# A change to a kernel

A Trainium2 kernel in Tile for eight cores. Each change is traced through the code before it is run; then its result is given, and at the end why.

## The inputs

From the reference program:

~~~python
D_MODEL = 1024
BATCH = 1
SEQ = 1024
DEPTH = 1
N_META = 16
CHUNK = 64
PAD_FRONT = CHUNK - N_META
N_BRANCH = 3
BRANCH_WIDTH = D_MODEL
NORM_EPS = 1e-6
DT_MIN = 0.001
DT_MAX = 0.1
SSD_HEAD_DIM = 64
SSD_HEADS = BRANCH_WIDTH // SSD_HEAD_DIM
SSD_WIDTH = SSD_HEADS * SSD_HEAD_DIM
SSD_GROUPS = 2
SSD_STATE = 128
SSD_CONV = 4
SSD_XBC = SSD_WIDTH + 2 * SSD_GROUPS * SSD_STATE
SC_WIDTH = BRANCH_WIDTH
SC_CONV = 3
DN_HEAD_DIM = 128
DN_HEADS = BRANCH_WIDTH // DN_HEAD_DIM
DN_WIDTH = DN_HEADS * DN_HEAD_DIM
DN_CONV = 4
IN_SIZES = (
    SSD_WIDTH,
    SSD_XBC,
    SSD_HEADS,
    SC_WIDTH,
    SC_WIDTH,
    SC_WIDTH,
    SC_WIDTH,
    3 * DN_WIDTH,
    DN_WIDTH,
    DN_HEADS,
    DN_HEADS,
    N_BRANCH * D_MODEL,
)
IN_WIDTH = sum(IN_SIZES)
kernel_name = "hybrid_ssd_shortconv_gdn_block"
_first_inputs = setup_float32
_narrow_inputs = setup_float32
~~~

The reference program's inputs, by name, type and shape, before any split over the cores:

~~~text
x: bfloat16 [1, 1024, 1024]
meta_tokens: bfloat16 [16, 1024]
norm_pre: bfloat16 [1, 1024]
norm_post: bfloat16 [1, 1024]
w_in: bfloat16 [1, 1024, 13856]
ssd_conv_w: bfloat16 [1, 4, 1536]
ssd_conv_b: bfloat16 [1, 1536]
ssd_dt_bias: bfloat16 [1, 16]
ssd_a_log: bfloat16 [1, 16]
ssd_d: bfloat16 [1, 16]
ssd_norm: bfloat16 [1, 1024]
sc_conv_w: bfloat16 [1, 3, 1024]
dn_conv_w: bfloat16 [1, 4, 3072]
dn_dt_bias: bfloat16 [1, 8]
dn_a_log: bfloat16 [1, 8]
dn_norm: bfloat16 [1, 128]
w_branch: bfloat16 [1, 3, 1024, 1024]
w_out: bfloat16 [1, 1024, 1024]
~~~

## The kernel

This version passes the check below. Parts that the changes do not touch are left out, as marked.

~~~python
import ml_dtypes
import numpy as np
from concourse import bass, mybir
F32 = mybir.dt.float32
BF = mybir.dt.bfloat16
ACT = mybir.ActivationFunctionType
OP = mybir.AluOpType
GROUPS = [list(range(8))]
C = 104
NC_ = 5
PT = C * NC_
OWN = PT // 8
OH = OWN + 3
HB = 4 * OWN
D = 1024
EPS = 1e-6
NCH = 2 * NC_
LEVELS = [1, 2, 4, 8, 16, 32, 64]
OFF = dict(z=0, x=1024, B=2048, C=2304, dt=2560, scb=2576, scc=3600, sch=4624, scg=5648,
           q=6672, k=7696, v=8720, dnz=9744, b=10768, a=10776, gate=10784)
def input_shard_spec():
    return {}
# ... lines 23 to 26 left out
    lev = []
    for b in LEVELS:
        same = (s // (2 * b)) == (l // (2 * b))
        lev.append((same & ((s // b) % 2 == 1) & ((l // b) % 2 == 0)) | (s == l))
    lev = np.stack(lev, axis=1).astype(np.float32)
# ... lines 32 to 37 left out
def kernel(tc, ins, outs):
# ... lines 39 to 53 left out
    with tc.sbuf_pool(name="big", bufs=1) as big, tc.sbuf_pool(name="cst", bufs=1) as cst, \
            tc.sbuf_pool(name="wk", bufs=2) as wk, \
            tc.psum_pool(name="psA", bufs=1) as psA, tc.psum_pool(name="psG", bufs=4) as psG:
        def ctile(shape, dt, name):
            return cst.tile(shape, dt, name=name)
        def pg(shape, dt=F32):
            return psG.tile(shape, dt, name="g", tag="g")
        XG, WB0, WB1, WB2, WO, SM = 16384, 33024, 49408, 65792, 82176, 98560
        def btile(shape, dt, name, off):
            return big.tile(shape, dt, name=name, offset=off)
# ... lines 64 to 85 left out
        slots = {nm: 2048 * i for i, nm in enumerate(("k", "q", "v", "x", "scc", "sch", "dnz", "z"))}
        slots.update({nm: 2048 * i for i, nm in enumerate(("scb", "scg", "g0", "g1"))})
        def load_w(nm, col, after=None):
            wt[nm] = wg2 if nm == "g2" else btile([128, 8, 128], BF, f"w_{nm}", slots[nm])
            if after is not None:
                nc.vector.tensor_copy(wt[nm][:, 0, 0:1], after)
            nc.sync.dma_start(out=wt[nm][:], in_=w_in[0, :, bass.ds(col, 128)].rearrange("(k p) c -> p k c", p=128))
# ... lines 93 to 100 left out
        CW = ("q", "k", "v", "x", "s")
# ... lines 102 to 131 left out
        post = {"k": kq[:, 0, :], "q": kq[:, 1, :]}
        for nm in ("v", "x", "B", "C"):
            post[nm] = ctile([128, 2 * PT], BF, f"p_{nm}")[:]
        rsm = ctile([OWN, 8, 2, 4], F32, "rsm")
        def pview(nm, p):
            return post[nm][:, p * PT:(p + 1) * PT].rearrange("p (r t) -> p r t", r=8)
# ... lines 138 to 142 left out
        def gather(p):
            cc.remote_dma_broadcast_einops(xg[p][:].rearrange("p r k t -> p r (k t)"),
                                           xs[p][:].rearrange("p k t -> p (k t)"),
                                           remote_sem=cc.sems[p], repeat="R p c -> S p R c")
            cc.wait_inc(cc.sems[p], 16, acquire=[xg[p][:]])
        for p in range(2):
            xn = btile([OH, D], BF, f"xn{p}", WO + 4096 + 2048 * p)
            ss = wk.tile([OH, 1], F32, name="ssx", tag="ssx")
            nc.scalar.activation(xn[:], xo[p][:], ACT.Square, accum_out=ss[:])
            nc.vector.tensor_scalar(ss[:], ss[:], 1.0 / D, EPS, OP.mult, OP.add)
            rs = wk.tile([OH, 1], F32, name="rsx", tag="rsx")
# ... lines 154 to 184 left out
        for hf in range(2):
# ... lines 186 to 194 left out
        for n in range(4):
            for k in range(5):
                if n < 2:
                    nc.scalar.activation(dgb[:, n, k, :], ident[:], ACT.Copy, scale=cwbf[:, n, k:k + 1])
        def own_bc(p):
            ps = pg([128, 4, OH])
            for n in range(4):
                for k in range(8):
                    nc.tensor.matmul(ps[:, n, :], lhsT=wbc[:, k, 128 * n:128 * n + 128], rhs=xc[p][:, k, :],
                                     start=k == 0, stop=k == 7, skip_group_check=True)
            hb_ = btile([128, 4, OH], BF, f"bch{p}", WB2 + 15104)
            nc.scalar.activation(hb_[:], ps[:], ACT.Copy)
            def second():
                pc = pg([128, 4, OWN])
                for n in range(4):
                    for k in range(5):
                        nc.tensor.matmul(pc[:, n, :], lhsT=dgb[:, n, k, :], rhs=hb_[:, n, k:k + OWN] if k < 4 else ones[:, 0:OWN],
                                         start=k == 0, stop=k == 4, skip_group_check=True)
                th = btile([128, 4, OWN], BF, f"bct{p}", WB2 + 15648)
                nc.scalar.activation(th[:], pc[:], ACT.Tanh)
                inc = 0
                for i, nm in enumerate(("B", "C")):
                    snd = btile([128, 2, 4, OWN], BF, f"s{nm}{p}", WB2 + 8192 + 1056 * (2 * p + i))
                    for q in range(2):
                        nc.vector.scalar_tensor_tensor(snd[:, q], th[:, 2 * i + q, :].unsqueeze(1).to_broadcast([128, 4, OWN]),
                                                       1.0, pc[:, 2 * i + q, :].unsqueeze(1).to_broadcast([128, 4, OWN]),
                                                       OP.add, OP.mult)
                    inc += cc.remote_dma_broadcast_einops(pview(nm, p), snd[:].rearrange("p a b t -> p (a b t)"),
                                                          remote_sem=cc.sems[8 + p], rearrange="R p (S t) -> S p R t")
                cc.wait_inc(cc.sems[8 + p], inc, acquire=[pview(nm, p) for nm in ("B", "C")])
            return second
        taps = dict(q=4, k=4, v=4, x=5, s=3)
        cwf = ctile([128, 5, 8], F32, "cwf")
        dg = {}
        def diag(names):
            n0, n1 = 0, len(names)
            pcw = pg([128, 5, 8], BF)
            for n in range(n0, n1):
# ... lines 233 to 249 left out
        m2 = ctile([C, 2, C], BF, "m2")
        lev = ctile([C, len(LEVELS), C], BF, "lev")
        sel = ctile([96, 30], BF, "sel")
        tri = ctile([C, C], F32, "tri")
# ... lines 254 to 257 left out
        nc.sync.dma_start(out=m2[:], in_=t_m2[:, :, :])
        nc.sync.dma_start(out=lev[:], in_=t_lev[:, :, :])
        bias3 = ctile([128, 3], BF, "bias3")
        alog3 = ctile([128, 3], BF, "alog3")
        for t, sname, dname in ((bias3, "ssd_dt_bias", "dn_dt_bias"), (alog3, "ssd_a_log", "dn_a_log")):
            nc.sync.dma_start(out=t[:, 0:2], in_=ins[sname][0:1, bass.ds(pid * 2, 2)].to_broadcast([128, 2]))
            nc.sync.dma_start(out=t[:, 2:3], in_=ins[dname][0:1, bass.ds(pid, 1)].to_broadcast([128, 1]))
        dvec = ctile([128, 1], BF, "dvec")
        for h in range(2):
            nc.sync.dma_start(out=dvec[64 * h:64 * h + 64, :],
                              in_=ins["ssd_d"][0:1, bass.ds(pid * 2 + h, 1)].to_broadcast([64, 1]))
        nc.sync.dma_start(out=snw[:], in_=ins["ssd_norm"][0].rearrange("(r p) -> p r", p=128))
        nc.sync.dma_start(out=dnw[:], in_=ins["dn_norm"][0].rearrange("(p a) -> p a", a=1))
        for nm in ("dnz", "scc", "sch"):
            load_w(nm, pid * 128 + OFF[nm])
        wb = [None] * 3
        def load_big(nm, src, off):
            t = btile([128, 8, D], BF, nm, off)
            for hf in range(4):
                nc.gpsimd.tensor_copy(t[:, 2 * hf, 0:1], post["x"][:, 0:1])
                nc.sync.dma_start(out=t[:, 2 * hf:2 * hf + 2, :],
                                  in_=src[256 * hf:256 * hf + 256, :].rearrange("(k p) c -> p k c", p=128))
            return t
        def load_wb(n, off):
            wb[n] = load_big(f"wb{n}", ins["w_branch"][0, n], off)
        turn = [0]
        def pair(shape=(128, HB)):
            turn[0] ^= 1
            return [psA.tile(list(shape), F32, name="pa", tag=f"pa{turn[0]}{h}") for h in range(2)]
        def proj(nm, p):
            ps = pair()
            w = wt[nm]
            for k in range(8):
                for h in range(2):
                    nc.tensor.matmul(ps[h][:], lhsT=w[:, k, :], rhs=xg[p][:, 4 * h:4 * h + 4, k, :],
                                     start=k == 0, stop=k == 7)
            return ps
        hist = {}
        halo = {}
        def evac(nm, ps, fill_):
            hl = 2 if nm == "s" else 3
            t = wk.tile([128, 3 + PT], BF, name="hist", tag="hist", bufs=3)
            if nm not in halo:
                halo[nm] = ctile([128, 3], BF, f"halo_{nm}")
                nc.vector.memset(t[:, 0:hl], 0.0)
                last = True
            else:
                nc.vector.tensor_copy(t[:, 0:hl], halo[nm][:, 0:hl])
                last = False
            for h in range(2):
                fill_(t[:, hl + h * HB:hl + h * HB + HB], ps[h], h)
            if last:
                nc.vector.tensor_copy(halo[nm][:, 0:hl], t[:, PT:PT + hl])
            return t
        def conv(nm, t):
            hl = 2 if nm == "s" else 3
            ps = pair()
            kk = taps[nm]
            for k in range(kk):
                for h in range(2):
                    nc.tensor.matmul(ps[h][:], lhsT=dg[nm][:, k, :], rhs=t[:, h * HB + k:h * HB + k + HB] if k <= hl else ones[:],
                                     start=k == 0, stop=k == kk - 1)
            return ps
        def silu(o, ps, scale):
            th = wk.tile([128, HB], BF, name="th", tag="th", bufs=3)
            nc.scalar.activation(th[:], ps[:], ACT.Tanh, scale=scale)
            nc.vector.scalar_tensor_tensor(o, th[:], 1.0, ps[:], OP.add, OP.mult)
        def convproj(nm, p):
            ps = proj(nm, p)
            hs = evac(nm, ps, lambda o, q, h: nc.scalar.activation(o, q[:], ACT.Copy))
            def second():
                pc = conv(nm, hs)
                for h in range(2):
                    t0 = p * PT + h * HB
                    silu(post[nm][:, t0:t0 + HB], pc[h], 1.0)
            return second
        zz = {}
        def zproj(nm, p):
            ps = proj(nm, p)
            zz[nm] = wk.tile([128, PT], BF, name=f"zz_{nm}", tag=f"zz_{nm}", bufs=1)
            for h in range(2):
                silu(zz[nm][:, h * HB:h * HB + HB], ps[h], 0.5)
        yb = {nm: [ctile([128, PT], BF, f"y_{nm}{p}") for p in range(2)] for nm in ("ssd", "dn")}
        gs = [None, None]
        def newgs(p):
            gs[p] = wk.tile([128, 8, 4, OWN], BF, name="gs", tag="gs", bufs=1)
        def gates(n, p):
            ps = proj(f"g{n}", p)
            for h in range(2):
                nc.scalar.activation(gs[p][:, 4 * h:4 * h + 4, n, :], ps[h][:].rearrange("p (r t) -> p r t", t=OWN),
                                     ACT.Tanh, scale=0.5)
        def scproj(p):
            csb, bsb, hs = [], [], []
            def scc():
                ps = proj("scc", p)
                for h in range(2):
                    t = wk.tile([128, HB], BF, name="csb", tag="csb")
                    nc.scalar.activation(t[:], ps[h][:], ACT.Copy)
                    csb.append(t)
            def sch():
                ps = proj("sch", p)
                hs.append(evac("s", ps, lambda o, q, h: nc.vector.tensor_tensor(o, q[:], csb[h][:], OP.mult)))
            def scb():
                ps = proj("scb", p)
                for h in range(2):
                    t = wk.tile([128, HB], BF, name="bsb", tag="bsb")
                    nc.scalar.activation(t[:], ps[h][:], ACT.Copy)
                    bsb.append(t)
            def scs():
                pc = conv("s", hs[0])
                for h in range(2):
                    nc.vector.tensor_tensor(csb[h][:], pc[h][:], bsb[h][:], OP.mult)
            def scg():
                ps = proj("scg", p)
                for h in range(2):
                    silu(bsb[h][:], ps[h], 0.5)
                    nc.gpsimd.tensor_tensor(gs[p][:, 4 * h:4 * h + 4, 3, :],
                                            csb[h][:].rearrange("p (r t) -> p r t", t=OWN),
                                            bsb[h][:].rearrange("p (r t) -> p r t", t=OWN), OP.mult)
            return [scc, sch, scb, scs, scg]
        rkk = [ctile([C, NC_, 2], F32, f"rkk{p}") for p in range(2)]
        nrm = [ctile([C, NC_, 2], F32, f"nrm{p}") for p in range(2)]
        s2 = [ctile([C, NC_, 2], F32, f"s2{p}") for p in range(2)]
        br = [ctile([C, NC_], F32, f"br{p}") for p in range(2)]
        br2 = [ctile([C, NC_], F32, f"br2{p}") for p in range(2)]
        ek = [ctile([C, NC_], F32, f"ek{p}") for p in range(2)]
        ec = [ctile([C, NC_], F32, f"ec{p}") for p in range(2)]
        dt2 = [ctile([C, NC_, 2], F32, f"dt2{p}") for p in range(2)]
        def prep(p):
            tl = slice(p * PT, (p + 1) * PT)
            sq = btile([128, 2, PT], BF, f"sq{p}", SM + 4160)
            nc.vector.tensor_tensor(sq[:], kq[:, :, tl], kq[:, :, tl], OP.mult)
            ps = pg([C, NC_, 2])
            for c in range(NC_):
                t0 = c * C
                for i in range(2):
                    nc.tensor.matmul(ps[:, c, i:i + 1], lhsT=sq[:, i, t0:t0 + C], rhs=onesb[:, 0:1],
                                     start=True, stop=True, skip_group_check=True)
            nc.vector.tensor_scalar(s2[p][:], ps[:], EPS, None, OP.add)
            s2f = s2[p][:].rearrange("p c i -> p (c i)")
            nc.gpsimd.tensor_tensor(rkk[p][:].rearrange("p c i -> p (c i)"), s2f, mhalf[0:C, 0, 0:10], OP.pow)
            nc.vector.tensor_tensor(nrm[p][:], s2[p][:], rkk[p][:], OP.mult)
        def prep_b(p):
            cs = slice(p * NC_, (p + 1) * NC_)
            rk = rkk[p][:, :, 0]
            nc.gpsimd.tensor_tensor(br[p][:], beta[:, cs], rk, OP.mult)
            nc.gpsimd.tensor_tensor(br2[p][:], br[p][:], rk, OP.mult)
            nc.gpsimd.tensor_tensor(ek[p][:], erem[:, cs, 2], rk, OP.mult)
            nc.vector.tensor_scalar(ec[p][:], s2[p][:, :, 1], 512.0 * EPS, None, OP.mult)
            nc.gpsimd.tensor_copy(dt2[p][:], sp[:, cs, 0:2])
        S = {}
        st = {}
        def chunk_prep(p, c):
            g = p * NC_ + c
            t0 = g * C
            tl = slice(t0, t0 + C)
            d = st[g] = {}
            pt = pg([C, 4, 128], BF)
            for i, nm in enumerate(("k", "v", "x", "B")):
                tr = nc.tensor.transpose(pt[:, i, :], post[nm][:, tl], ident[:])
                if i == 0:
                    mark[0] = tr
            R2 = wk.tile([C, 256], BF, name="R2", tag="R2", bufs=10)
            kd = wk.tile([C, 128], BF, name="kd", tag="kd", bufs=10)
            xc = wk.tile([C, 2, 64], BF, name="xc", tag="xc", bufs=3)
            xd = wk.tile([C, 2, 64], BF, name="xd", tag="xd", bufs=3)
            bt = wk.tile([C, 128], BF, name="bt", tag="bt", bufs=3)
            nc.vector.tensor_scalar(R2[:, 0:128], pt[:, 1, :], nrm[p][:, c, 0:1], None, OP.mult)
            nc.scalar.activation(R2[:, 128:256], pt[:, 0, :], ACT.Copy, scale=necg[:, g:g + 1])
            nc.scalar.activation(kd[:], pt[:, 0, :], ACT.Copy, scale=ek[p][:, c:c + 1])
            nc.vector.tensor_tensor(xc[:], pt[:, 2, :].rearrange("p (h e) -> p h e", h=2),
                                    dt2[p][:, c, :].unsqueeze(2).to_broadcast([C, 2, 64]), OP.mult)
            nc.scalar.activation(bt[:], pt[:, 3, :], ACT.Copy)
            nc.gpsimd.tensor_tensor(xd[:], xc[:], erem[:, g, 0:2].unsqueeze(2).to_broadcast([C, 2, 64]), OP.mult)
            pb = pg([128, 3, C])
            for i in range(3):
                nc.tensor.matmul(pb[:, i, :], lhsT=sel[:, 3 * g + i:3 * g + i + 1].to_broadcast([96, 128]), rhs=R96[:], start=i == 0, stop=False,
                                 skip_group_check=True)
            ea = wk.tile([128, 3, C], BF, name="ea", tag="ea", bufs=2)
            nc.scalar.activation(ea[:], pb[:], ACT.Exp)
            nc.tensor.matmul(pb[0:C], lhsT=ident[0:C, 0:C], rhs=m2[:, 1, :].unsqueeze(1).to_broadcast([C, 3, C]),
                             start=False, stop=True, skip_group_check=True)
            dec = wk.tile([C, 3, C], BF, name="dec", tag="dec", bufs=2)
            for i in range(3):
                nc.scalar.activation(dec[:, i, :], pb[0:C, i, :], ACT.Exp, bias=ncum[:, g, i:i + 1])
            qe = wk.tile([128, C], BF, name="qe", tag="qe", bufs=10)
            nc.gpsimd.tensor_tensor(qe[:], post["q"][:, tl], ea[:, 2, :], OP.mult)
            ce = wk.tile([128, 2, C], BF, name="ce", tag="ce", bufs=3)
            nc.gpsimd.tensor_tensor(ce[:], post["C"][:, tl].unsqueeze(1).to_broadcast([128, 2, C]), ea[:, 0:2, :], OP.mult)
            dm = wk.tile([C, C], BF, name="dm", tag="dm", bufs=2)
            nc.gpsimd.tensor_tensor(dm[:], dec[:, 2, :], m2[:, 0, :], OP.mult)
            pk = pg([C, 3, C])
            nc.tensor.matmul(pk[:, 0:2, :], lhsT=post["k"][:, tl], rhs=kq[:, :, tl], start=True, stop=True)
            nc.tensor.matmul(pk[:, 2, :], lhsT=post["B"][:, tl], rhs=post["C"][:, tl], start=True, stop=True)
            LT = wk.tile([C, C], BF, name="LT", tag="LT", bufs=10)
            QK = wk.tile([C, C], BF, name="QK", tag="QK", bufs=10)
            nc.vector.scalar_tensor_tensor(LT[:], pk[:, 0, :], br2[p][:, c:c + 1], dm[:], OP.mult, OP.mult)
            nc.vector.scalar_tensor_tensor(QK[:], pk[:, 1, :], rkk[p][:, c, 0:1], dec[:, 2, :], OP.mult, OP.mult)
            ml = wk.tile([C, 2, C], BF, name="ml", tag="ml", bufs=3)
            nc.vector.tensor_tensor(ml[:], dec[:, 0:2, :], pk[:, 2, :].unsqueeze(1).to_broadcast([C, 2, C]), OP.mult)
            d.update(R2=R2, kd=kd, xc=xc, xd=xd, bt=bt, qe=qe, ce=ce, LT=LT, QK=QK, ml=ml)
        def inverse(batches):
            X = [None] * len(batches)
            XT = [None] * len(batches)
            idc = ident[0:C, 0:C]
            for i, b in enumerate(LEVELS):
                lastl = i == len(LEVELS) - 1
                T = []
                for q, gs_ in enumerate(batches):
                    n = len(gs_)
                    pT = pg([C, n, C])
                    mm = nc.tensor.matmul(pT[:], lhsT=idc, rhs=idc.unsqueeze(1).to_broadcast([C, n, C]), start=True,
                                          stop=False, skip_group_check=True)
                    if q == 0:
                        mark[0] = mm
                    for j, g in enumerate(gs_):
                        nc.tensor.matmul(pT[:, j, :], lhsT=st[g]["LT"][:], rhs=idc if X[q] is None else X[q][:, j, :],
                                         start=False, stop=True, skip_group_check=True)
                    t = wk.tile([C, n, C], BF, name="T", tag="T", bufs=3)
                    nc.vector.tensor_tensor(t[:], pT[:], lev[:, i, :].unsqueeze(1).to_broadcast([C, n, C]), OP.mult)
                    T.append(t)
                for q, gs_ in enumerate(batches):
                    n = len(gs_)
                    pXT = pg([C, n, C])
                    for j, g in enumerate(gs_):
                        nc.tensor.matmul(pXT[:, j, :], lhsT=T[q][:, j, :], rhs=idc if X[q] is None else XT[q][:, j, :],
                                         start=True, stop=True, skip_group_check=True)
                    Xn = T[q]
                    if X[q] is not None and not lastl:
                        pX = pg([C, n, C])
                        for j, g in enumerate(gs_):
                            nc.tensor.matmul(pX[:, j, :], lhsT=XT[q][:, j, :], rhs=T[q][:, j, :],
                                             start=True, stop=True, skip_group_check=True)
                        Xn = wk.tile([C, n, C], BF, name="X", tag="X", bufs=4)
                        nc.vector.tensor_copy(Xn[:], pX[:])
                    XTn = wk.tile([C, n, C], BF, name="XT", tag="XT", bufs=4)
                    nc.scalar.activation(XTn[:], pXT[:], ACT.Copy)
                    X[q], XT[q] = Xn, XTn
                yield
            for q, gs_ in enumerate(batches):
                for j, g in enumerate(gs_):
                    st[g]["XT"] = XT[q][:, j, :]
        def gdn_a(p, c):
            g = p * NC_ + c
            d = st[g]
            pu = pg([C, 256])
            mark[0] = nc.tensor.matmul(pu[:], lhsT=d["XT"], rhs=d["R2"][:], start=True, stop=True)
            uw = d["R2"]
            nc.vector.tensor_scalar(uw[:], pu[:], br[p][:, c:c + 1], None, OP.mult)
            pgp = pg([128, 256])
            nc.tensor.matmul(pgp[:, 0:128], lhsT=uw[:, 128:256], rhs=d["kd"][:], start=True, stop=True)
            nc.tensor.matmul(pgp[:, 128:128 + C], lhsT=uw[:, 128:256], rhs=d["QK"][:], start=True, stop=True)
            GT = wk.tile([128, 128], BF, name="GT", tag="GT", bufs=5)
            nc.scalar.activation(GT[:], pgp[:, 0:128], ACT.Copy)
            PTt = wk.tile([128, C], BF, name="PTt", tag="PTt", bufs=5)
            nc.vector.tensor_tensor(PTt[:], pgp[:, 128:128 + C], d["qe"][:], OP.add)
            d.update(GT=GT, PTt=PTt)
        def gdn_b(p, c):
            g = p * NC_ + c
            d = st[g]
            uw = d["R2"]
            first = "b" not in S
            ps = pg([128, 128])
            mark[0] = nc.tensor.matmul(ps[:], lhsT=d["kd"][:], rhs=uw[:, 0:128], start=True, stop=first)
            Sb_old = S.get("b")
            if not first:
                nc.tensor.matmul(ps[:], lhsT=d["GT"][:], rhs=Sb_old[:], start=False, stop=True)
            po = pg([C, 128])
            nc.tensor.matmul(po[:], lhsT=d["QK"][:], rhs=uw[:, 0:128], start=True, stop=first)
            if not first:
                nc.tensor.matmul(po[:], lhsT=d["PTt"][:], rhs=Sb_old[:], start=False, stop=True)
            Sb = wk.tile([128, 128], BF, name="Sb", tag="Sb", bufs=3)
            Sf = wk.tile([128, 128], F32, name="Sf", tag="Sf", bufs=3)
            if first:
                nc.vector.tensor_copy(Sb[:], ps[:])
                nc.vector.tensor_copy(Sf[:], ps[:])
            else:
                nc.vector.scalar_tensor_tensor(Sb[:], S["f"][:], etot[:, g, 2:3], ps[:], OP.mult, OP.add)
                nc.vector.scalar_tensor_tensor(Sf[:], S["f"][:], etot[:, g, 2:3], ps[:], OP.mult, OP.add)
            S["b"], S["f"] = Sb, Sf
            on = wk.tile([C, 128], BF, name="on", tag="on")
            ss = wk.tile([C, 1], F32, name="sso", tag="sso", bufs=4)
            nc.scalar.activation(on[:], po[:], ACT.Square, accum_out=ss[:])
            nc.gpsimd.tensor_scalar(ss[:], ss[:], 4.0 / 128, ec[p][:, c:c + 1], OP.mult, OP.add)
            f = wk.tile([C, 1], F32, name="fo", tag="fo", bufs=4)
            nc.gpsimd.tensor_tensor(f[:], ss[:], mhalf[0:C, 0, 0:1], OP.pow)
            nc.scalar.activation(on[:], po[:], ACT.Copy, scale=f[:])
            d["on"] = on
        def gdn_c(p, c):
            d = st[p * NC_ + c]
            pt = pg([128, C], BF)
            nc.tensor.transpose(pt[:], d["on"][:], ident[0:C, 0:C])
            nc.vector.scalar_tensor_tensor(yb["dn"][p][:, c * C:c * C + C], pt[:], dnh[:],
                                           zz["dnz"][:, c * C:c * C + C], OP.mult, OP.mult)
        def chunk_ssd(p, c):
            g = p * NC_ + c
            t0 = g * C
            d = st[g]
            py = pg([128, C])
            first = "hb" not in S
            for h in range(2):
                hs = slice(64 * h, 64 * h + 64)
                nc.tensor.matmul(py[hs, :], lhsT=d["xc"][:, h, :], rhs=d["ml"][:, h, :], start=True, stop=first,
                                 skip_group_check=True)
                if not first:
                    nc.tensor.matmul(py[hs, :], lhsT=S["hb"][:, hs], rhs=d["ce"][:, h, :], start=False, stop=True,
                                     skip_group_check=True)
            if g < NCH - 1:
                ps = pg([128, 128])
                nc.tensor.matmul(ps[:], lhsT=d["bt"][:], rhs=d["xd"][:].rearrange("p h e -> p (h e)"),
                                 start=True, stop=True)
                hf = wk.tile([128, 128], F32, name="hf", tag="hf", bufs=3)
                hb = wk.tile([128, 128], BF, name="hb", tag="hb", bufs=3)
                if first:
                    nc.vector.tensor_copy(hf[:], ps[:])
                else:
                    for h in range(2):
                        hs = slice(64 * h, 64 * h + 64)
                        nc.vector.scalar_tensor_tensor(hf[:, hs], S["hf"][:, hs], etot[:, g, h:h + 1], ps[:, hs],
                                                       OP.mult, OP.add)
                nc.gpsimd.tensor_copy(hb[:], hf[:])
                S["hb"], S["hf"] = hb, hf
            yv = wk.tile([128, C], BF, name="yv", tag="yv")
            nc.vector.scalar_tensor_tensor(yv[:], post["x"][:, t0:t0 + C], dvf[:], py[:], OP.mult, OP.add)
            nc.vector.tensor_tensor(yb["ssd"][p][:, c * C:c * C + C], yv[:], zz["z"][:, c * C:c * C + C], OP.mult)
        def a2a(nm, p):
            src = gs[p][:].rearrange("p s n t -> p (s n t)") if nm == "gs" else yb[nm][p][:]
            n = 4 if nm == "gs" else 1
            o, sem = r_in[nm, p], cc.sems[2 + lanes.index((nm, p))]
            inc = cc.remote_dma_broadcast_einops(o[:], src, remote_sem=sem, rearrange="R p (S t) -> S p R t")
            cc.wait_inc(sem, inc, acquire=[o[:]])
            return o[:].rearrange("p r (n t) -> p r n t", n=n)
        def ssd_norm(r4):
            r = r4[:, :, 0, :]
            q = wk.tile([128, 8, OWN], BF, name="sqs", tag="sqs", bufs=1)
            nc.scalar.activation(q[:], r, ACT.Square)
            ps = pg([OWN, 2])
# ... lines 595 to 597 left out
            v = wk.tile([OWN, 2], F32, name="rsv", tag="rsv", bufs=1)
            nc.vector.tensor_scalar(v[:], ps[:], 1.0 / 512, 4.0 * EPS, OP.mult, OP.add)
            rs = wk.tile([OWN, 2], F32, name="rss", tag="rss", bufs=1)
            nc.gpsimd.tensor_tensor(rs[:], v[:], mhalf[0:OWN, 0, 0:2], OP.pow)
            o = wk.tile([128, 8, OWN], BF, name="yns", tag="yns", bufs=1)
            nc.vector.tensor_tensor(o[:], r, snw[:].unsqueeze(2).to_broadcast([128, 8, OWN]), OP.mult)
            rd = wk.tile([OWN, 2, OWN], F32, name="rd", tag="rd", bufs=1)
            for gI in range(2):
# ... lines 606 to 608 left out
            for gI in range(2):
                js = slice(4 * gI, 4 * gI + 4)
                nc.vector.tensor_tensor(o[:, js, :], o[:, js, :],
                                        pr[:, gI, :].unsqueeze(1).to_broadcast([128, 4, OWN]), OP.mult)
            return o[:]
        def branch(n, p, y, gr, acc):
            if n == 2:
                o = btile([128, 8, OWN], BF, f"mg{p}", SM + 6208)
            else:
                o = acc if acc is not None else btile([128, 8, OWN], F32, f"acc{p}", SM + 4096)
            pss = pair((128, 4, OWN))
            for mh in range(2):
# ... lines 621 to 629 left out
                else:
                    tmp = wk.tile([128, 4, OWN], F32, name="btmp", tag="btmp", bufs=1)
                    nc.vector.scalar_tensor_tensor(tmp[:], gr[:, ms, n, :], 1.0, ps[:], OP.add, OP.mult)
                    nc.vector.tensor_tensor(o[:, ms, :], tmp[:], acc[:, ms, :], OP.add)
            return o
        xr = [kq[:].rearrange("p a t -> p (a t)")[0:OWN, D * p:D * p + D] for p in range(2)]
        def load_rows():
            nc.sync.dma_start(out=xr[0][0:16], in_=x_d[bass.ds(((pid + 7) % 8) * OWN + OWN - 16, 16), :])
            nc.sync.dma_start(out=xr[0][16:OWN], in_=x_d[bass.ds(pid * OWN, OWN - 16), :])
            nc.sync.dma_start(out=xr[1][:], in_=x_d[bass.ds(pid * OWN + PT - 16, OWN), :])
        def final(p, merged, nq):
            res = btile([OWN, D], BF, f"res{p}", (SM, WB1)[p])
            ssf = wk.tile([OWN, 2], F32, name="ssf", tag="ssf")
            pos = pair((OWN, 512))
            for mh in range(2):
                for hf in range(2):
                    for m in range(4 * mh, 4 * mh + 4):
                        nc.tensor.matmul(pos[hf][:], lhsT=merged[:, m, :], rhs=wo[0][:, m, 512 * hf:512 * hf + 512],
                                         start=m == 0, stop=m == 7)
            for hf in range(2):
                junk = btile([OWN, 512], BF, f"junk{p}{hf}", SM + 2048 + 1024 * hf)
                nc.scalar.activation(junk[:], pos[hf][:], ACT.Square, scale=float(D) ** -0.5, accum_out=ssf[:, hf:hf + 1])
            s1 = wk.tile([OWN, 1], F32, name="s1", tag="s1")
            nc.vector.tensor_scalar(s1[:], ssf[:, 0:1], ssf[:, 1:2], 4.0 * EPS, OP.add, OP.add)
            rs = wk.tile([OWN, 1], F32, name="rsf", tag="rsf")
            nc.gpsimd.tensor_tensor(rs[:], s1[:], mhalf[0:OWN, 0, 0:1], OP.pow)
            w = D // nq
            for q in range(nq):
                cs = slice(w * q, w * q + w)
                c0 = (w * q) % 512
                tmp = btile([OWN, w], BF, f"rtmp{p}{q}", SM + 2048 + 2 * w * q)
                nc.vector.scalar_tensor_tensor(tmp[:], pos[w * q // 512][:, c0:c0 + w], rs[:], npost[0:OWN, cs],
                                               OP.mult, OP.mult)
                nc.vector.tensor_tensor(res[:, cs], tmp[:], xr[p][:, cs], OP.add)
            return res
# ... lines 665 to 681 left out
            def __init__(self):
                self.items, self.pending = [], None
            def step(self, n=1):
                for _ in range(n):
                    nxt = self.items.pop(0)() if self.items else None
                    if self.pending is not None:
                        self.pending()
                    self.pending = nxt
            def flush(self):
                while self.items or self.pending is not None:
                    self.step()
        fill = Filler()
        def cp(nm, p):
            return lambda: convproj(nm, p)
        def zp(nm, p):
            return lambda: zproj(nm, p)
        raw = ctile([C, NCH, 4], F32, "raw")
        pst = pg([C, NCH, 4])
        def small(p):
            smr = btile([4, 2, HB], F32, f"smr{p}", SM + 2080 * p)
            pss = pair((4, 4, OWN))
            for h in range(2):
                for r in range(4):
                    nc.tensor.transpose(pss[h][:, r, :], rsm[:, 4 * h + r, p, :], identf[0:OWN, 0:OWN])
                nc.scalar.activation(smr[:, h, :], pss[h][:].rearrange("p r t -> p (r t)"), ACT.Copy)
            sm = smr[:].rearrange("p h t -> p (h t)")
            def second():
                for c in range(NC_):
                    nc.tensor.transpose(pst[:, p * NC_ + c, :], sm[:, c * C:c * C + C], identf[0:4, 0:4])
            return second
        t1 = ctile([C, NCH, 3], F32, "t1")
        ab = ctile([C, NCH, 3], F32, "ab")
        nea = ctile([128, 3], F32, "nea")
        sp = ctile([C, NCH, 3], F32, "sp")
        da = ctile([C, NCH, 3], F32, "da")
        cum = ctile([C, NCH, 3], F32, "cum")
        tot = ctile([128, NCH, 3], F32, "tot")
        ncum = ctile([C, NCH, 3], F32, "ncum")
        etot = ctile([128, NCH, 3], F32, "etot")
        erem = ctile([C, NCH, 3], F32, "erem")
        necg = ctile([C, NCH], F32, "necg")
        beta = ctile([C, NCH], F32, "beta")
        r1 = ctile([30, C], F32, "r1")
        r2 = ctile([30, C], F32, "r2")
# ... lines 726 to 729 left out
        def chain_a():
            nc.vector.tensor_copy(raw[:], pst[:])
            nc.vector.tensor_tensor(t1[:], raw[:, :, 0:3], bias3[0:C, :].unsqueeze(1).to_broadcast([C, NCH, 3]), OP.add)
            nc.vector.scalar_tensor_tensor(ab[:], t1[:], -1.0, t1[:], OP.mult, OP.max)
            nc.scalar.activation(beta[:], raw[:, :, 3], ACT.Tanh, scale=0.5)
# ... lines 735 to 739 left out
            nc.vector.scalar_tensor_tensor(sp[:], t1[:], 0.0, ab[:], OP.max, OP.add)
            nc.vector.scalar_tensor_tensor(da[:], sp[:], -1.0, nea[0:C, :].unsqueeze(1).to_broadcast([C, NCH, 3]),
                                           OP.mult, OP.mult)
        def chain_b():
            psc = pg([128, 2, 32])
            nc.tensor.matmul(psc[0:C, 0, 0:30], lhsT=tri[:], rhs=daf, start=True, stop=True)
            nc.tensor.matmul(psc[:, 1, 0:30], lhsT=onesf[:], rhs=daf, start=True, stop=True)
            nc.vector.tensor_copy(cumf, psc[0:C, 0, 0:30])
            nc.vector.tensor_copy(totf, psc[:, 1, 0:30])
            nc.vector.tensor_scalar(ncum[:], cum[:], -1.0, None, OP.mult)
            nc.scalar.activation(etot[:], tot[:], ACT.Exp)
            nc.vector.tensor_tensor(erem[:], tot[0:C], cum[:], OP.subtract)
            nc.scalar.activation(erem[:], erem[:], ACT.Exp)
            nc.scalar.activation(necg[:], cum[:, :, 2], ACT.Exp)
            nc.vector.tensor_scalar(necg[:], necg[:], -1.0, None, OP.mult)
        def chain_c():
            psr = pg([32, C])
            nc.tensor.transpose(psr[0:30, :], cumf, identf[0:C, 0:C])
            nc.vector.tensor_copy(R96[0:30, :], psr[0:30, :])
            nc.vector.tensor_tensor(r1[:], psr[0:30, :], R96[0:30, :], OP.subtract)
            nc.vector.tensor_copy(R96[32:62, :], r1[:])
            nc.vector.tensor_copy(lo[:], r1[:])
            nc.vector.tensor_tensor(r2[:], r1[:], lo[:], OP.subtract)
            nc.vector.tensor_copy(R96[64:94, :], r2[:])
        def vecs():
            nc.vector.scalar_tensor_tensor(dnh[:], post["x"][:, 0:1], 0.0, dnw[:], OP.mult, OP.add)
            nc.vector.scalar_tensor_tensor(dvf[:], post["x"][:, 0:1], 0.0, dvec[:], OP.mult, OP.add)
        dnh = ctile([128, 1], F32, "dnh")
        dvf = ctile([128, 1], F32, "dvf")
        fill.items += [cp("k", 0), cp("q", 0), cp("v", 0), lambda: small(0), lambda: small(1), lambda: prep(0), cp("x", 0),
                       lambda: chain_a(), lambda: own_bc(0), zp("z", 0), lambda: chain_b(), zp("dnz", 0), lambda: chain_c(), lambda: vecs(), lambda: own_bc(1)]
        fill.step(15)
        mark = [None]
        def recurrence():
            inv = [inverse([[p * NC_ + c for c in (0, 1, 2)], [p * NC_ + c for c in (3, 4)]]) for p in range(2)]
            for c in range(NC_):
                chunk_prep(0, c)
                chunk_ssd(0, c)
                yield
            rec["ssd", 0] = a2a("ssd", 0)
            for i in range(len(LEVELS)):
                next(inv[0])
                if i < NC_:
                    chunk_prep(1, i)
                if 1 <= i <= NC_:
                    chunk_ssd(1, i - 1)
                yield
            next(inv[0], None)
            rec["ssd", 1] = a2a("ssd", 1)
            load_rows()
            for i in range(len(LEVELS)):
                if i == 1:
                    gdn_a(0, 3)
                    gdn_a(0, 4)
                next(inv[1])
                if i == 0:
                    for c in range(3):
                        gdn_a(0, c)
                if i >= 2:
                    gdn_b(0, i - 2)
                if i >= 3:
                    gdn_c(0, i - 3)
                yield
            next(inv[1], None)
            gdn_c(0, NC_ - 1)
            rec["dn", 0] = a2a("dn", 0)
            gdn_a(1, 0)
            for c in range(NC_):
                if c < NC_ - 1:
                    gdn_a(1, c + 1)
                gdn_b(1, c)
                if c > 0:
                    gdn_c(1, c - 1)
                yield
            gdn_c(1, NC_ - 1)
            rec["dn", 1] = a2a("dn", 1)
        def reload(names):
            for nm in names:
                load_w(nm, pid * 128 + (OFF["gate"] + int(nm[1]) * D if nm[0] == "g" else OFF[nm]))
        def run(gen, plan):
            for n in plan:
                with tc.high_priority(offset=300):
                    more = next(gen, None)
                fill.step(n)
            with tc.high_priority(offset=300):
                next(gen, None)
        rec = {}
        prep_b(0)
        gt = [[lambda n=n, p=p: gates(n, p) for n in range(3)] for p in range(2)]
        def misc():
            prep_b(1)
            reload(("scb", "scg", "g0", "g1", "g2"))
            newgs(0)
        sc0, sc1 = scproj(0), scproj(1)
        def seq(*fs):
            def go():
                for f in fs:
                    r = f()
                return r
            return go
        npost = ctile([128, D], BF, "npost")
        nc.gpsimd.tensor_copy(npost[:, 0:1], post["x"][:, 0:1])
        nc.sync.dma_start(out=npost[:], in_=ins["norm_post"][0:1, :].to_broadcast([128, D]))
        load_wb(1, WB1)
        load_wb(0, WB0)
        wo = []
        def load_rest():
            load_wb(2, WB2)
            wo.append(load_big("wo", ins["w_out"][0], WO))
        def send_gs(p):
            rec["gs", p] = a2a("gs", p)
        mg = [None, None]
        ysn = [None, None]
        def norm_ssd(p):
            ysn[p] = ssd_norm(rec["ssd", p])
        def mix(n, p):
            gr = rec["gs", p]
            y = ysn[p] if n == 0 else gr[:, :, 3, :] if n == 1 else rec["dn", p][:, :, 0, :]
            mg[p] = branch(n, p, y, gr, mg[p])
        def last_gs(p):
            send_gs(p)
            if p == 0:
                newgs(1)
        res = [None, None]
        def fin(p, nq):
            res[p] = final(p, mg[p], nq)
        fill.items += [cp("k", 1), cp("q", 1), cp("v", 1), lambda: prep(1), cp("x", 1), misc, zp("z", 1)]
        fill.items += [seq(load_rest, sc0[0])] + sc0[1:] + gt[0][:2]
        fill.items += [gt[0][2], seq(lambda: last_gs(0), sc1[0])] + sc1[1:] + [lambda: norm_ssd(0)]
        fill.items += [zp("dnz", 1)] + gt[1] + [seq(lambda: send_gs(1), lambda: mix(1, 0))]
        fill.items += [lambda: mix(0, 0), lambda: mix(2, 0), lambda: norm_ssd(1), lambda: fin(0, 2), lambda: mix(1, 1), lambda: mix(0, 1)]
        run(recurrence(), [2, 1, 1, 1, 2] + [1] * 7 + [1] * 7 + [1] * 5)
        fill.flush()
        blk.__exit__(None, None, None)
        og = [[btile([OWN, 8, 1024], BF, "og0", 0)],
              [btile([OWN, 8, 256], BF, f"og1{q}", 16384 + 4096 * q) for q in range(4)]]
        with tc.collective(replica_groups=GROUPS, shared_outs=[t[:] for o in og for t in o], sems=5) as co:
            send_out(co, 0, 0, res[0], og[0])
            mix(2, 1)
            fin(1, 4)
            send_out(co, 1, 1, res[1], og[1])
~~~

## The check

Each version is built for the chip and then run in the instruction-level simulator with its race detector on. The run must end, and the outputs must be finite and agree with the reference within bounds. A version can fail by a data race, a semaphore race, a deadlock, NaN or inf, wrong values, a read of memory that it has not written, or a refusal by the build. The simulator fills memory that was never written with NaN and refuses most reads of bytes that still belong to an earlier tile. Tile gives a tile its slot at its first write; tiles of one tag take their slots in the order in which the code first writes them, while other ready work may be reordered; a deadlock over slots is found when the kernel is built. The race detector takes semaphore waits and drains, with what follows from them, as order. Queue order serves between TensorE's matmuls and transposes, except in the row-tile case below; on another engine it does not order a compute instruction's write after an earlier compute instruction's read, whatever the distance. It also counts as data races, when nothing orders them, two engines on one PSUM bank and 32-partition quadrant, reads included; two matmuls from different row tiles of one tiling mode into one bank and quadrant; and two Pool instructions in which different Q7 cores both read or both write the same 16 partitions, the cores being counted from each operand's start partition. A wait on an engine's compute instruction covers its earlier compute instructions. Most reads of SBUF or PSUM bytes last written under another tensor's name are refused, padding included.

## Change 1, to the kernel above

~~~diff
--- before.py
+++ after.py
@@ -274,7 +274,8 @@
         def load_big(nm, src, off):
             t = btile([128, 8, D], BF, nm, off)
             for hf in range(4):
-                nc.gpsimd.tensor_copy(t[:, 2 * hf, 0:1], post["x"][:, 0:1])
+                if nm != "wb2":
+                    nc.gpsimd.tensor_copy(t[:, 2 * hf, 0:1], post["x"][:, 0:1])
                 nc.sync.dma_start(out=t[:, 2 * hf:2 * hf + 2, :],
                                   in_=src[256 * hf:256 * hf + 256, :].rearrange("(k p) c -> p k c", p=128))
             return t
@@ -334,9 +335,9 @@
         zz = {}
         def zproj(nm, p):
             ps = proj(nm, p)
-            zz[nm] = wk.tile([128, PT], BF, name=f"zz_{nm}", tag=f"zz_{nm}", bufs=1)
+            zz[nm, p] = wk.tile([128, PT], BF, name=f"zz_{nm}", tag=f"zz_{nm}", bufs=2)
             for h in range(2):
-                silu(zz[nm][:, h * HB:h * HB + HB], ps[h], 0.5)
+                silu(zz[nm, p][:, h * HB:h * HB + HB], ps[h], 0.5)
         yb = {nm: [ctile([128, PT], BF, f"y_{nm}{p}") for p in range(2)] for nm in ("ssd", "dn")}
         gs = [None, None]
         def newgs(p):
@@ -456,6 +457,12 @@
             ml = wk.tile([C, 2, C], BF, name="ml", tag="ml", bufs=3)
             nc.vector.tensor_tensor(ml[:], dec[:, 0:2, :], pk[:, 2, :].unsqueeze(1).to_broadcast([C, 2, C]), OP.mult)
             d.update(R2=R2, kd=kd, xc=xc, xd=xd, bt=bt, qe=qe, ce=ce, LT=LT, QK=QK, ml=ml)
+        ring = {"T": [0, 4, 0], "X": [0, 6, 3328], "XT": [0, 6, 8320]}
+        def itile(nm, n):
+            r = ring[nm]
+            t = btile([C, 4, C], BF, nm, WB2 + r[2] + 832 * (r[0] % r[1]))
+            r[0] += 1
+            return t[:, 0:n, :]
         def inverse(batches):
             X = [None] * len(batches)
             XT = [None] * len(batches)
@@ -473,8 +480,8 @@
                     for j, g in enumerate(gs_):
                         nc.tensor.matmul(pT[:, j, :], lhsT=st[g]["LT"][:], rhs=idc if X[q] is None else X[q][:, j, :],
                                          start=False, stop=True, skip_group_check=True)
-                    t = wk.tile([C, n, C], BF, name="T", tag="T", bufs=3)
-                    nc.vector.tensor_tensor(t[:], pT[:], lev[:, i, :].unsqueeze(1).to_broadcast([C, n, C]), OP.mult)
+                    t = itile("T", n)
+                    nc.vector.tensor_tensor(t, pT[:], lev[:, i, :].unsqueeze(1).to_broadcast([C, n, C]), OP.mult)
                     T.append(t)
                 for q, gs_ in enumerate(batches):
                     n = len(gs_)
@@ -488,10 +495,10 @@
                         for j, g in enumerate(gs_):
                             nc.tensor.matmul(pX[:, j, :], lhsT=XT[q][:, j, :], rhs=T[q][:, j, :],
                                              start=True, stop=True, skip_group_check=True)
-                        Xn = wk.tile([C, n, C], BF, name="X", tag="X", bufs=4)
-                        nc.vector.tensor_copy(Xn[:], pX[:])
-                    XTn = wk.tile([C, n, C], BF, name="XT", tag="XT", bufs=4)
-                    nc.scalar.activation(XTn[:], pXT[:], ACT.Copy)
+                        Xn = itile("X", n)
+                        nc.vector.tensor_copy(Xn, pX[:])
+                    XTn = itile("XT", n)
+                    nc.scalar.activation(XTn, pXT[:], ACT.Copy)
                     X[q], XT[q] = Xn, XTn
                 yield
             for q, gs_ in enumerate(batches):
@@ -548,7 +555,7 @@
             pt = pg([128, C], BF)
             nc.tensor.transpose(pt[:], d["on"][:], ident[0:C, 0:C])
             nc.vector.scalar_tensor_tensor(yb["dn"][p][:, c * C:c * C + C], pt[:], dnh[:],
-                                           zz["dnz"][:, c * C:c * C + C], OP.mult, OP.mult)
+                                           zz["dnz", p][:, c * C:c * C + C], OP.mult, OP.mult)
         def chunk_ssd(p, c):
             g = p * NC_ + c
             t0 = g * C
@@ -579,7 +586,7 @@
                 S["hb"], S["hf"] = hb, hf
             yv = wk.tile([128, C], BF, name="yv", tag="yv")
             nc.vector.scalar_tensor_tensor(yv[:], post["x"][:, t0:t0 + C], dvf[:], py[:], OP.mult, OP.add)
-            nc.vector.tensor_tensor(yb["ssd"][p][:, c * C:c * C + C], yv[:], zz["z"][:, c * C:c * C + C], OP.mult)
+            nc.vector.tensor_tensor(yb["ssd"][p][:, c * C:c * C + C], yv[:], zz["z", p][:, c * C:c * C + C], OP.mult)
         def a2a(nm, p):
             src = gs[p][:].rearrange("p s n t -> p (s n t)") if nm == "gs" else yb[nm][p][:]
             n = 4 if nm == "gs" else 1
@@ -771,45 +778,31 @@
         fill.step(15)
         mark = [None]
         def recurrence():
-            inv = [inverse([[p * NC_ + c for c in (0, 1, 2)], [p * NC_ + c for c in (3, 4)]]) for p in range(2)]
-            for c in range(NC_):
-                chunk_prep(0, c)
-                chunk_ssd(0, c)
+            inv = inverse([[0, 1, 2, 3], [4, 5, 6, 7], [8, 9]])
+            for p in range(2):
+                for c in range(NC_):
+                    chunk_prep(p, c)
+                    if c > 0:
+                        chunk_ssd(p, c - 1)
+                    yield
+                chunk_ssd(p, NC_ - 1)
+                rec["ssd", p] = a2a("ssd", p)
+            load_rows()
+            for _ in inv:
                 yield
-            rec["ssd", 0] = a2a("ssd", 0)
-            for i in range(len(LEVELS)):
-                next(inv[0])
-                if i < NC_:
-                    chunk_prep(1, i)
-                if 1 <= i <= NC_:
-                    chunk_ssd(1, i - 1)
-                yield
-            next(inv[0], None)
-            rec["ssd", 1] = a2a("ssd", 1)
-            load_rows()
-            for i in range(len(LEVELS)):
-                if i == 1:
-                    gdn_a(0, 3)
-                    gdn_a(0, 4)
-                next(inv[1])
-                if i == 0:
-                    for c in range(3):
-                        gdn_a(0, c)
-                if i >= 2:
-                    gdn_b(0, i - 2)
-                if i >= 3:
-                    gdn_c(0, i - 3)
-                yield
-            next(inv[1], None)
-            gdn_c(0, NC_ - 1)
-            rec["dn", 0] = a2a("dn", 0)
-            gdn_a(1, 0)
-            for c in range(NC_):
-                if c < NC_ - 1:
-                    gdn_a(1, c + 1)
-                gdn_b(1, c)
-                if c > 0:
-                    gdn_c(1, c - 1)
+            gdn_a(0, 0)
+            gdn_a(0, 1)
+            for g in range(NCH):
+                p, c = divmod(g, NC_)
+                if g < NCH - 2:
+                    gdn_a((g + 2) // NC_, (g + 2) % NC_)
+                if g == NCH - 2:
+                    load_wb(2, WB2)
+                gdn_b(p, c)
+                if g > 0:
+                    gdn_c((g - 1) // NC_, (g - 1) % NC_)
+                if g == NC_:
+                    rec["dn", 0] = a2a("dn", 0)
                 yield
             gdn_c(1, NC_ - 1)
             rec["dn", 1] = a2a("dn", 1)
@@ -844,7 +837,6 @@
         load_wb(0, WB0)
         wo = []
         def load_rest():
-            load_wb(2, WB2)
             wo.append(load_big("wo", ins["w_out"][0], WO))
         def send_gs(p):
             rec["gs", p] = a2a("gs", p)
@@ -864,11 +856,11 @@
         def fin(p, nq):
             res[p] = final(p, mg[p], nq)
         fill.items += [cp("k", 1), cp("q", 1), cp("v", 1), lambda: prep(1), cp("x", 1), misc, zp("z", 1)]
-        fill.items += [seq(load_rest, sc0[0])] + sc0[1:] + gt[0][:2]
-        fill.items += [gt[0][2], seq(lambda: last_gs(0), sc1[0])] + sc1[1:] + [lambda: norm_ssd(0)]
-        fill.items += [zp("dnz", 1)] + gt[1] + [seq(lambda: send_gs(1), lambda: mix(1, 0))]
+        fill.items += [seq(load_rest, sc0[0])] + sc0[1:]
+        fill.items += gt[0] + [seq(lambda: last_gs(0), sc1[0])]
+        fill.items += [zp("dnz", 1)] + sc1[1:] + [lambda: norm_ssd(0)] + gt[1] + [seq(lambda: send_gs(1), lambda: mix(1, 0))]
         fill.items += [lambda: mix(0, 0), lambda: mix(2, 0), lambda: norm_ssd(1), lambda: fin(0, 2), lambda: mix(1, 1), lambda: mix(0, 1)]
-        run(recurrence(), [2, 1, 1, 1, 2] + [1] * 7 + [1] * 7 + [1] * 5)
+        run(recurrence(), [2, 1, 1, 1, 2] + [1] * 5 + [1, 0, 1, 0, 1, 0, 1] + [1] * 10)
         fill.flush()
         blk.__exit__(None, None, None)
         og = [[btile([OWN, 8, 1024], BF, "og0", 0)],
~~~

### Trace

1. The hunks in order.
- `load_big`: the Pool touch write is skipped for `wb2`, whose first writer becomes the SP DMA.
- `zproj`: key becomes `(nm, p)`, tags `zz_z` and `zz_dnz` go from 1 to 2 bufs.
- `itile`: new rings inside region `WB2`: T 4 slots at 0, X 6 at 3328, XT 6 at 8320, each 832 bytes.
- `inverse`: T, X and XT come from the rings rather than pool `wk`.
- `gdn_c`, `chunk_ssd`: read `zz["dnz", p]` and `zz["z", p]`.
- `recurrence`: one inverse over batches of 4, 4 and 2 chunks; GDN pipelined two ahead; `load_wb(2, WB2)` at g == 8.
- `load_rest` loses `load_wb(2, WB2)`; fill list and plan are reordered.

2. Plan against generator. The plan has 5 + 5 + 7 + 10 = 27 entries. `recurrence` yields 5 per p (10), 7 from `for _ in inv`, and 10 in the `NCH` loop: 27. The closing `next(gen, None)` runs `gdn_c(1, 4)` and the last `a2a`. On the eighth resumption `inverse` stores `st[g]["XT"]` and stops, just before `gdn_a(0, 0)`. The counts agree.

3. Fill positions. The plan takes 7 + 5 + 4 + 10 = 26 items. Items 1 to 7 (k, q, v, prep, x, misc, z for p = 1) land after yields 1 to 5; `load_rest` with `scc` to `scg` after 6 to 10; three gates and `last_gs(0)` during the inverse; `dnz` after yield 18; `send_gs(1)` with `mix(1, 0)` after yield 27. The flush runs the rest.

4. Does `chunk_prep(1, 0)`, run on the sixth resumption, find its inputs? The step for `misc` also runs the pending `second` of x. The k and q `second`s ran before `prep(1)`, and v's in the same step after it; `prep(1)` reads only `kq`. `prep_b(1)` in `misc` writes `ek[1]`, `br2[1]`, `dt2[1]`. The `second` of `own_bc(1)`, left pending by `fill.step(15)`, runs at the first later step and issues the B and C gather with its `cc.wait_inc`. Everything is written in code order before use.

5. Gate buffers. z for p = 1 is now written before `chunk_ssd(0, 4)`, which has moved after yield 5. Would it overwrite z for p = 0? Its tile is the second of two bufs, and `zz["z", p]` names the right one. `zz["dnz", 1]` is written after yield 18 (g = 0) and first read by `gdn_c(1, 0)` at g = 6. A `gdn_c(0, c)` reads the other tile.

6. Chunk tiles. R2, kd, qe, LT and QK have 10 bufs for 10 chunks. xc, xd, bt, ce and ml have 3; `chunk_ssd(p, c - 1)` follows `chunk_prep(p, c)`, so two are live. At the turn, `chunk_ssd(0, 4)` precedes `chunk_prep(1, 0)`. GT and PTt have 5 bufs with three chunks outstanding. `on` has two: `gdn_b(g)` allocates its tile before `gdn_c(g-1)` reads the older, and `gdn_b(g+1)` needs that older one, whose reader is already emitted. No slot cycle appears.

7. PSUM shapes. `pg([C, 4, C])` takes 4 × 104 × 4 = 1664 bytes of a 2048-byte bank, and the identity matmul has 416 output columns, below 512. The first matmul of `pT` has start=True over all columns, then each j adds with start=False; the Trainium skill says such a matmul adds where the bit is set, and the first one set them all. In `pXT` and `pX` each j uses start=True and clears bits in the bank, but nothing accumulates there afterwards and the data stays. Every one of these tiles is evacuated to SBUF by an operation that needs no later PSUM tile, so the four `g` slots rotate.

8. Rings by hand. Level 0: T slots 0, 1, 2, also kept as X; XT slots 0, 1, 2. Level 1: T q0 takes slot 3; T q1 takes slot 0, whose last reader, `pT` of q0 at level 1, is already emitted; T q2 takes slot 1, read last by `pT` of q1. Level 2: T q0 takes slot 2, released by `pT` of q2 at level 1. X: levels 1 to 5 take 15 tiles, three a level over six slots; each is read only by the next level's `pT`. XT: 21 tiles; level i + 2 reuses level i's slots after level i + 1 has read them. The last three sit in slots 0, 1, 2 until `gdn_a`. No reuse has to wait for later code.

9. Do equal names "T", "X" and "XT" in a pool with bufs=1 collide? All printed `btile` names elsewhere are distinct, so this use is new. Each call carries an explicit offset, which places the tile; whether the name also forms a rotating tag for placed tiles is not printed. It stays a risk rather than a finding.

10. Bytes. A tile is 4 × 104 × 2 = 832. T ends at 3328, X at 8320, XT at 13312, inside 16384. XT overlaps the `snd` tiles at 8192 to 12416, read by the B and C sends. The previous `wb2` tile covered the same bytes and was written earlier, after the same sends, so no reader is newly exposed; the overlap is ordered as for any tiles at these offsets. `bch` at 15104 and `bct` at 15648 lie above the rings. For the batch of two, `t[:, 0:n, :]` limits writes and reads to the same 416 bytes, so no unwritten part is read.

11. Operands. `itile` returns an AP; `X[q][:, j, :]`, `T[q][:, j, :]` and `d["XT"]` slice it to [104, 104] at partition 0. VectorE writes T and X, ScalarE writes XT, all SBUF bf16 from one PSUM input. The operands are legal.

12. `wb2`. At g = 8 every `gdn_a` has been emitted, the last, `gdn_a(1, 4)`, at g = 7, so all XT readers precede the load. The removed touch gave the load a dependence on `post["x"]`; does the DMA need it? The overwrite is ordered by release of the overlapping tiles, and `load_w` in `reload` already makes a DMA the first writer over reused offsets. The four DMAs cover k = 0 to 7 fully. The first reader is `mix(2, 0)`, item 28, in the flush, after `wb[2]` is set. The load waits only on work that precedes it, so no cycle forms.

13. Remaining orders. `load_rows` overwrites `kq` after all `chunk_prep` calls and both `prep` calls. `rec["dn", 0]` follows `gdn_c(0, 4)` at g = 5. `last_gs(0)` comes after `scg` and the three gates, and `newgs(1)` precedes `scg` for p = 1. `csb` and `bsb` keep their users in sequence around `zp("dnz", 1)`. Each `a2a` has its own semaphore through `lanes.index((nm, p))`, so the changed send order mixes no counts. `r_in` placement, `branch` and `send_out` are left out.

14. Space: the `wk` tags T, X, XT leave (11 × 624 = 6864 bytes of data, before padding) and the two gate tags add 2 × 1040 = 2080. The pool shrinks.

15. Weighing. No fault follows from the printed lines. The riskiest new access is the ring in `WB2` with repeated names, followed by the `wb2` load; the order of step 8 and `if g == NCH - 2` after the last `gdn_a` close it. The forecast is a pass, with the repeated names as residual risk.

Verdict before the run: it passes the check (chance of passing: 77 in 100).

### Result

The version passed the check.

## Why change 1 passed

A near version deadlocked:

~~~text
concourse.bass_interp.DeadlockException: Deadlock detected!
Tile wb2_2235 (needed by I-2236, InstTensorCopy from kernel.py::277) is waiting for a slot of tag 'offset=65792 bytes=16384 bufs=1 align_bytes=32' of pool 'big' (bufs=1); live tiles on the bytes of that tag's free slots: XT_2166.
If tiles on the same bytes must be live at the same time, give one of them other bytes, for example with offset= or a larger ring window.
Core 0, ins I-2237, InstDMACopy from kernel.py::278 deadlocked waiting for instruction I-2236, InstTensorCopy from kernel.py::277 to complete in instruction I-2237
[cut]
~~~

From that version to this one:

~~~diff
--- before.py
+++ after.py
@@ -275,5 +275,6 @@
             t = btile([128, 8, D], BF, nm, off)
             for hf in range(4):
-                nc.gpsimd.tensor_copy(t[0:C, 2 * hf, 0:1], (st[0]["XT"][0:C, 0:1] if nm == "wb2" else post["x"][0:C, 0:1]))
+                if nm != "wb2":
+                    nc.gpsimd.tensor_copy(t[:, 2 * hf, 0:1], post["x"][:, 0:1])
                 nc.sync.dma_start(out=t[:, 2 * hf:2 * hf + 2, :],
                                   in_=src[256 * hf:256 * hf + 256, :].rearrange("(k p) c -> p k c", p=128))
@@ -335,7 +336,7 @@
         def zproj(nm, p):
             ps = proj(nm, p)
-            zz[nm] = wk.tile([128, PT], BF, name=f"zz_{nm}", tag=f"zz_{nm}", bufs=2)
+            zz[nm, p] = wk.tile([128, PT], BF, name=f"zz_{nm}", tag=f"zz_{nm}", bufs=2)
             for h in range(2):
-                silu(zz[nm][:, h * HB:h * HB + HB], ps[h], 0.5)
+                silu(zz[nm, p][:, h * HB:h * HB + HB], ps[h], 0.5)
         yb = {nm: [ctile([128, PT], BF, f"y_{nm}{p}") for p in range(2)] for nm in ("ssd", "dn")}
         gs = [None, None]
@@ -555,5 +556,5 @@
             nc.tensor.transpose(pt[:], d["on"][:], ident[0:C, 0:C])
             nc.vector.scalar_tensor_tensor(yb["dn"][p][:, c * C:c * C + C], pt[:], dnh[:],
-                                           zz["dnz"][:, c * C:c * C + C], OP.mult, OP.mult)
+                                           zz["dnz", p][:, c * C:c * C + C], OP.mult, OP.mult)
         def chunk_ssd(p, c):
             g = p * NC_ + c
@@ -586,5 +587,5 @@
             yv = wk.tile([128, C], BF, name="yv", tag="yv")
             nc.vector.scalar_tensor_tensor(yv[:], post["x"][:, t0:t0 + C], dvf[:], py[:], OP.mult, OP.add)
-            nc.vector.tensor_tensor(yb["ssd"][p][:, c * C:c * C + C], yv[:], zz["z"][:, c * C:c * C + C], OP.mult)
+            nc.vector.tensor_tensor(yb["ssd"][p][:, c * C:c * C + C], yv[:], zz["z", p][:, c * C:c * C + C], OP.mult)
         def a2a(nm, p):
             src = gs[p][:].rearrange("p s n t -> p (s n t)") if nm == "gs" else yb[nm][p][:]
@@ -796,5 +797,5 @@
                 if g < NCH - 2:
                     gdn_a((g + 2) // NC_, (g + 2) % NC_)
-                if g == 0:
+                if g == NCH - 2:
                     load_wb(2, WB2)
                 gdn_b(p, c)
~~~

The weakest place is `load_wb(2, WB2)`. Its tile covers all 16384 bytes of the region that now holds the rings, and the last `XT` tiles stay live there until `gdn_a` reads `d["XT"]`. The guard `if g == NCH - 2:` puts the load at g == 8. The last `gdn_a(1, 4)` is issued at g == 7, so every `XT` reader precedes the load. With `if nm != "wb2":` the first writer is a DMA that reads no ring tile, so the release of `XT` waits on nothing behind the load.

The near version loads at `g == 0`, where only three `gdn_a` calls have been issued. Its touch also reads `st[0]["XT"]` while writing the new tile. I-2236 therefore needs a slot whose bytes belong to a tile that I-2236 itself still reads.

The message names wb2_2235, I-2236 and live tile XT_2166; I-2237, the DMA, waits behind I-2236. The tile of chunks 0 to 3 must be live there, because I-2236 still reads it, and the message lists one live tile, so XT_2166 is that tile. The `XT` tiles of chunks 4 to 9, whose `gdn_a` calls stand after the load at g == 0, are not listed, so the early position is not what the message reports. The touch left in at g == 8 was not run, but the self-read would remain. The `zz` lines of the diff play no part in the deadlock; without `p` in the key, `chunk_ssd(0, 4)` would read the z gate of p = 1.

The deciding rule, stated by the message: a tile cannot take bytes on which another tile is still live. This is found at build, so no program reaches a chip.

The trace in hindsight. The forecast was right. Step 12 decided it: the load needs no touch, and no `gdn_a` waits behind it. Step 8 supports it.

Step 10 leaves out an overlap with the `snd` tiles. "XT overlaps the `snd` tiles" omits the last X slot, 7488 to 8320, which overlaps them too. Its 12416 counts four strides of 1056 bytes, which is 1040 bytes of data padded to a multiple of 32; the data itself ends at 12400. Neither changes the result.

The other counts hold: 27 plan entries, 26 items, 832 and 1664 bytes, and 6864 and 2080 as bytes of data, before each slot is padded to a multiple of 32.

The run settles the doubt of step 9 about repeated names; the near message agrees, since its tag carries offset and bytes. Step 9 rested on an unprinted rule, and step 13 left `r_in`, `branch` and `send_out` open.

To carry over. When a large load moves onto bytes that hold a ring of live tiles, check that the load's first write does not itself read one of those tiles, and that no reader of them has to wait for the load.
